# A change to a kernel

A Trainium2 kernel in raw Bass. Each change is traced through the code before it is run; then its result is given, and at the end why.

## The inputs

From the reference program:

~~~python
D_MODEL = 2048
BATCH = 1
SEQ = 256
DEPTH = 1
A_HEADS = 16
A_KV_HEADS = 4
A_HEAD_DIM = 64
A_GROUP = A_HEADS // A_KV_HEADS
WINDOW = 128
A_BLOCK = 128
A_Q_WIDTH = A_HEADS * A_HEAD_DIM
A_KV_WIDTH = A_KV_HEADS * A_HEAD_DIM
N_BUCKETS = 32
MAX_DISTANCE = 128
B_HEADS = 4
B_KEY_DIM = 128
B_VAL_DIM = 256
B_QK_WIDTH = B_HEADS * B_KEY_DIM
B_V_WIDTH = B_HEADS * B_VAL_DIM
B_GATE_RANK = 16
B_GATE_TAU = 16.0
B_CHUNK = 64
D_FF = -(-(8 * D_MODEL) // (3 * 256)) * 256
EPS = 1e-6
NEG_INF = -1e30
IN_SPLITS = (A_Q_WIDTH, A_KV_WIDTH, A_KV_WIDTH,
             B_QK_WIDTH, B_QK_WIDTH, B_V_WIDTH, B_GATE_RANK, B_V_WIDTH,
             D_MODEL, D_MODEL)
IN_WIDTH = sum(IN_SPLITS)
CHUNK = 64
Q_BLOCK = 128
ROPE_THETA = 500000.0
N_MEM = 256
MLA_HEADS = 8
MLA_NOPE = 128
MLA_ROPE = 64
MLA_V = 128
MLA_Q_LORA = 512
MLA_KV_LORA = 256
DSA_HEADS = 8
DSA_HEAD_DIM = 128
DSA_ROT = DSA_HEAD_DIM // 4
IDX_HEADS = 16
IDX_DIM = 64
IDX_ROT = IDX_DIM // 4
TOPK_MAX = 256
X_HEADS = 4
def setup_inputs(seed=0):
    out = dict(first_inputs(seed))
    for name, value in second_inputs(seed + 1).items():
        if name != "x":
            out[name + "_2"] = value
    return out
def setup_inputs(seed=0):
    import zlib
    import numpy as np
    out = dict(_drawn_inputs(seed))
    spreads = {}
    factors = {'sinks': 4.952,
     'gla_norm_g': 3.458,
     'g_cq_2': 8.0,
     'g_ckv_2': 8.0,
     'g_cross_2': 8.0,
     'g_mem_2': 8.0,
     'g_mlp_2': 9.563,
     'g_final_2': 7.934}
    for name, (base, spread) in spreads.items():
        noise = np.random.default_rng([zlib.crc32(name.encode()), seed]).standard_normal(out[name].shape)
        drawn = base * np.exp(spread * noise) if base else spread * noise
        out[name] = __import__('jax').numpy.asarray(drawn.astype(out[name].dtype))
    for name, factor in factors.items():
        out[name] = (out[name] * factor).astype(out[name].dtype)
    return out
~~~

## The kernel

This version passes the check below. Parts that the changes do not touch are left out, as marked.

~~~python
from contextlib import ExitStack
import numpy as np
import concourse.bass as bass
from concourse import mybir
F32 = mybir.dt.float32
F32R = mybir.dt.float32r
I32 = mybir.dt.int32
ALU = mybir.AluOpType
ACT = mybir.ActivationFunctionType
X = mybir.AxisListType.X
P = 128
SEQ, D = 256, 2048
NT = SEQ // P
DC = D // P
# ... lines 15 to 22 left out
G_HEADS, G_KEY, G_VAL, G_RANK, CHUNK = 4, 128, 256, 16, 64
# ... lines 24 to 27 left out
TOPK = 64
TWO_PI = 2 * np.pi
TWO_PI_PARTS = (6.28125, float(np.float16(TWO_PI - 6.28125)), float(TWO_PI - 6.28125 - float(np.float16(TWO_PI - 6.28125))))
PI_BELOW = float(np.nextafter(np.float32(np.pi), np.float32(0)))
ROUND = 1.5 * 2.0 ** 23
C_HEADS, C_DIM = 4, 128
D_FF1, D_FF2 = 5632, 8192
PLAN = "001S010S11S01"
SEVENS = 3
OWN_PLACE = (0, 2)
NEAR, FAR, START, EARLY = "near", "far", "start", "early"
def sevens(n, plans, home=NEAR, ring=((), ()), sums="pool", lhs="hT", by="pool"):
    return dict(n=n, plans=plans, home=home, ring=ring, sums=sums, lhs=lhs, by=by)
DOWN = sevens((4, 4), ("00101101S01S01S01S01", "0010S101S010S10S1101"), ring=((1, 3), (1, 3)), sums="dve")
# ... lines 42 to 47 stand in the diff
def pair_tiles():
    k, s, out = [0, 0], 0, []
    plain = (0, 4, 5, 6, 7)
    for x in PLAN:
        if x == "S":
            s += 1
            out += [(0, s, 0), (1, s, 1)]
        else:
            b = int(x)
            out.append((b, plain[k[b]], None))
            k[b] += 1
    return out
PAIRS = pair_tiles()
SEVEN_AT = [i for i, x in enumerate(PAIRS) if x[2] == 0]
APART = [SEVEN_AT[q] + h for q in OWN_PLACE for h in range(2)]
IN_RING = [sum(k % RING == s for k in range(16) if k not in APART) for s in range(RING)]
FIRST_AT, LAST_AT = ([[i for i, x in enumerate(PAIRS) if x[0] == b and x[2] is None][j] for b in range(2)] for j in (0, -1))
IN1_GLOW = 3 * COLS + 4 * COLS
IN1_OBG = IN1_GLOW + G_RANK
IN1_GA = IN1_OBG + G_HEADS * G_VAL
IN1_GB = IN1_GA + D
# ... lines 69 to 103 left out
for j in range(4):
    if j:
        xp(f"x{j}", "x", 512 * j, 128, 4, "xT", 4 * j, "gain")
    xp(f"mem{j}", "mem", 512 * j, 128, 4, "memT", 4 * j, "split")
    xp(f"u{j}", "u", 512 * j, 128, 4, "xT", 4 * j, "split")
    xp(f"merged{j}", "merged", 512 * j, 128, 4, "xT", 4 * j, "split")
xp("x0a", "x", 0, 128, 2, "xT", 0, "gain")
xp("x0b", "x", 256, 128, 2, "xT", 2, "gain")
xp("ak", "qkva", 1024, 128, 2, "akT", 0, "halves")
for j in range(2):
# ... lines 114 to 116 left out
    xp(f"yb{j}", "gla", 512 * j, 128, 4, "yT", 8 + 4 * j, "split")
xp("glow", "glow", 0, 16, 1, "glowT", 0, "dve")
xp("gq", "gla", 0, 128, 4, "gqT", 0, "act")
xp("gk", "gla", 512, 128, 4, "gkT", 0, "act")
# ... lines 121 to 125 left out
for j in range(2):
    xp(f"mq{j}", "mq", j, 128, 4, "mqT", 4 * j, "act")
    xp(f"mk{j}", "mkv", j, 128, 4, "mkT", 4 * j, "act")
    xp(f"a{j}", "mout", 512 * j, 128, 4, "xT", 4 * j, "split")
    xp(f"sq{j}", "dsa", 512 * j, 128, 4, "sqT", 4 * j, "act")
    xp(f"sk{j}", "dsa", 1024 + 512 * j, 128, 4, "skT", 4 * j, "dve")
    xp(f"s{j}", "dsa", 512 * j, 128, 4, "xT", 8 + 4 * j, "split")
# ... lines 133 to 147 left out
GROUP0 = {k: [g[0] for g in GROUPS].index(k) for k in "AMSC"}
NGROUPS = {k: sum(g[0] == k for g in GROUPS) for k in "AMSC"}
def attention_slots(kind):
    a, n = GROUP0[kind], NGROUPS[kind]
    slots = []
    for j in range(n + 2):
# ... lines 154 to 158 left out
        slots.append(slot)
    return slots
NORM_OF = {"w_k_cross_2": 0, "w_v_cross_2": 0, "w_in": 1, "w_ffn_gate": 2, "w_ffn_up": 2, "w_in_2": 4, "w_q_cross_2": 5,
           "w_up_2": 6}
def make_block(w, k0, kc, c0, n, lhs, l0, evac, arg=0, needs=(), turn=0):
    return dict(w=w, k0=k0, kc=kc, c0=c0, n=n, lhs=lhs, l0=l0, evac=evac, arg=arg, needs=needs, norm=NORM_OF.get(w), ahead=0, turn=turn,
# ... lines 165 to 170 left out
def block_pair(w, k0, kc, c0, needs, turn, plan, group, between={}, to=None):
    what, arg = to or ("add", c0)
    b = [make_block(w, k0, kc, c0 + 512 * j, 512, group["lhs"], 0, what, arg + 512 * j, needs, turn) for j in range(2)]
    if to:
        for x in b:
            x["own"] = True
    plain = [k for k in range(kc // CK) if not 1 <= k <= group["n"]]
    k, q, out, part, tiles = [0, 0], 0, [], 0, 0
    for x in plan:
        if x == "S":
            assert min(k) >= 1 and max(k) < len(plain)
            at = [n for n, y in enumerate(out) if y[0] in ("tile", "seven")]
            out[at[-1]:at[-1]] = [("half", h, q, group) for h in range(2)]
            i = at[-2] + (out[at[-2]][0] == "seven")
            out[i:i] = [("summed", sum(y[0] == "tile" for y in out[i:]), q, group)]
            out.append(("seven", b[0], b[1], q, group))
            q += 1
            continue
        j = int(x)
        out.append(("tile", dict(b[1], ahead=1) if j and k[0] < len(plain) else b[j], plain[k[j]]))
        k[j] += 1
        out += between.get(tiles, ())
        tiles += 1
        if q == group["n"] and part < 4:
            out.append(("shared_to", b[0], b[1], group) if to else ("shared", c0, part, group))
            part += 4 if to else 1
        if k[j] == len(plain):
            out.append(("evac", b[j], (0, 1)))
    assert k == [len(plain)] * 2 and q == group["n"], (plan, k, q)
    return out, [("shared", c0, p, group) for p in range(part, 4)]
def both(name):
    return [("T", name, t) for t in range(NT)]
def weave(dense, slots, every):
    out, slots, n, given = [], list(slots), 0, 0
    for s in dense:
        out.append(s)
        if s[0] == "tile":
            n += 1
            if n >= every * (given + 1) and slots:
                out += slots.pop(0)
                given += 1
    for s in slots:
        out += s
    return out
def tile_apart(s):
    return [("part", s[1], s[2], t) for t in range(NT)]
def weave_before_lower(dense, slots):
    out, slots = [], list(slots)
    for s in dense:
        if s[0] == "tile" and slots:
            out += [s + ("lower later",)] + slots.pop(0) + [("lead_lo",)]
        else:
            out.append(s)
    for s in slots:
        out += s
    return out
# ... lines 227 to 230 left out
def into_norm(n, blocks, turns):
    out = []
    for j, b in enumerate(blocks):
# ... lines 234 to 243 left out
def group_of(plan, half, turn, kc):
    first = (CK + turn) % kc
    assert first + CK * max(plan["n"]) <= kc
    return dict(n=plan["n"][half], summed=max(plan["n"]), l0=first, home=plan["home"], ring=plan["ring"][half], sums=plan["sums"],
                lhs=plan["lhs"], by=plan["by"], clear=None)
def with_sums(steps, group, units):
    first = [i for i, s in enumerate(steps) if s[0] == "summed"][0]
    i = [n for n, s in enumerate(steps[:first]) if s[0] == "tile"][-1]
    return [("h_sums", group, units)] + steps[:i] + [("h_split", group)] + steps[i:]
def schedule():
    S = []
    w = lambda c0, n, evac, arg=0, needs=(): block_steps("w_in", 0, DC, c0, n, "xT", 0, evac, arg, needs)
    T = lambda j, t: ("T", f"x{j}", t)
    ssq = lambda n, j: [("ssq", n, j, t) for t in range(NT)]
    roots = lambda n: [("rstd", n, t) for t in range(NT)]
    first = w(0, 512, "qkva", 0, {0: "x0a", 1: "x0b", 2: "x1", 4: "x2", 6: "x3"})
    part = lambda k, t: ("part", first[0][1], k, t)
    S += [("warm", 0), ("gain_T",), T("0a", 0), ("lead",), ("warm", 1), T("0a", 1), ("lead",), part(0, 0), part(0, 1)]
    S += [T("0b", 0), T("0b", 1), ("lead",), part(1, 0), T(1, 0), part(1, 1), T(1, 1), ("lead",)]
    S += [part(2, 0), T(2, 0), part(2, 1), T(2, 1), ("lead",), ("lead",)]
    g = group_of(QKV, 0, 0, DC)
    S += weave(first[3:], [[T(3, 0)] + ssq(1, 0), [T(3, 1)] + ssq(1, 1), ssq(1, 2), ssq(1, 3) + roots(1), [("h_sums", g, 0)]], 1)
    S += [("half_rms",)]
    S += block_pair("w_in", 0, DC, 512, (), 0, QKV["plans"][0], g, {1: [("bias_row",), ("h_split", g)]}, ("qkva", 512))[0]
    dense = []
    output_gate = [w(IN1_OBG + c0 - skip, n + skip, "obg", c0) for c0, n, skip in ((0, 384, G_RANK), (384, 320, 0), (704, 320, 0))]
    dense += output_gate[0]
# ... lines 271 to 278 stand in the diff
    slots += [[("state", h)] for h in (0, 2)]
    slots += [[("gla_att", t), ("gla_gain", t)] for t in range(NT)]
    slots += [[("gla_out", 0, 0)], [("gla_out", 0, 2)], [("gla_squares", 0), ("gla_out", 1, 0)], [("gla_root", 0), ("gla_out", 1, 2)]]
# ... lines 282 to 290 stand in the diff
        S += weave(block_steps("w_proj_b", 0, 8, 512 * j, 512, "yT", 8, "merge", 512 * j, ("yb0", "yb1") if not j else ()),
                   [[("h_sums", g[0], 0)] if j == 3 else [], both(f"merged{j - 1}")] if j else [], 1)
    S += [("load_x",), ("gain", 2)]
    merged = tuple(f"merged{j}" for j in range(4))
    one, rest = block_pair("w_out", 0, DC, 0, merged, 0, OUT["plans"][0], g[0], {0: [("h_split", g[0])], 3: both("merged3")})
    two, more = block_pair("w_out", 0, DC, 1024, (), 0, OUT["plans"][1], g[1],
                           {0: rest[:1], 1: rest[1:], 6: pieces_of_norm(2, 0), 8: pieces_of_norm(2, 1), 9: both("u0"), 11: both("u1")})
    assert not more
    S += one + two + pieces_of_norm(2, 2) + pieces_of_norm(2, 3)
    def down(w, k0, turn, units, more, *last):
        needs = (None,) * (6 - len(last)) + last
        g = [group_of(DOWN, half, turn, 24) for half in range(2)]
        one, rest = block_pair(w, k0, 24, 0, needs, turn, DOWN["plans"][0], g[0], {4 - i: both(x) for i, x in enumerate(last[::-1])})
        two, left_over = block_pair(w, k0, 24, 1024, (), turn, DOWN["plans"][1], g[1], {1 + i: [x] for i, x in enumerate(rest)})
        return with_sums(one, g[0], units) + two + left_over + [("sums_back",)] * more
    gate = lambda j, needs=(): ("w_ffn_gate", 0, DC, 512 * j, 512, "xT", 0, "silu", 0, needs)
    up = lambda j: block_steps("w_ffn_up", 0, DC, 512 * j, 512, "xT", 0, "glu", 0)
    first = make_block(*gate(0, U_NEEDS))
    S += after_tiles([("tile", first, k) for k in range(8)], {0: roots(2), 1: both("u2"), 2: both("u3")}) + [("evac", first, (0, 1))]
    S += [("x_sums",)] + weave(up(0), [[], [("angles",)], [], [], [("x_split",)]], 1) + [("swiglu_up", 0, 6)]
    S += down("w_ffn_down", 0, 0, 4, True, "glu6")
    S += [("swiglu_up", 5, 6, "apart"), ("gain", 3), ("gain", 4)]
    g = group_of(REST_GLU, 0, 4, 20)
    norms = [pieces_of_norm(3, j) for j in range(4)]
    one, rest = block_pair("w_ffn_down", 24, 20, 0, hidden_needs("glu5", 5), 4, REST_GLU["plans"][0], g, {4: both("glu5")})
# ... lines 316 to 318 left out
    w = lambda c0, n, evac, arg=0: block_steps("w_in_2", 0, DC, c0, n, "xT", 0, evac, arg)
    S += out_of_norm(3, make_block("w_in_2", 0, DC, IN2_CQ, 416, "xT", 0, "c", 0, U_NEEDS))
    S += weave(w(IN2_CQ + 416, 416, "c", 416), [[("norm_x", j, t)] for j in range(4) for t in range(NT)], 1)
    S += [("c_squares",)]
    dense = []
    for j in range(3):
        dense += w(IN2_QI + 368 * j, 368, "idx", 368 * j)
    S += weave(dense, [[("c_root",)], [("c_norm",)], [("key_zeros",), ("rope", "kr")], [], both("cq"), both("ckv"), both("kr")], 2)
    S += [("rope", "idx")]
    dense = []
    for j in range(4):
        dense += block_steps("w_qb_2", 0, 4, 384 * j, 384, "cT", 0, "mq", 384 * j, () if j else ("cq",))
    for j in range(4):
        dense += block_steps("w_kvb_2", 0, 2, 512 * j, 512, "cT", 4, "mkv", 512 * j, () if j else ("ckv",))
    dense += [("rope", "mq")]
    for j in range(5):
        dense += w(IN2_QD + 512 * j, 512, "dsa", 512 * j)
        dense += [("rope", "dsa")] * (j == 3)
    slots = [[], [], []] + [both(f"iq{j}") for j in range(2)] + [both("ik")]
    slots += [[("idx", t, h)] for t in range(NT) for h in range(0, I_HEADS, 2)]
    slots += [both(f"mk{j}") for j in range(2)] + [both(f"mq{j}") for j in range(2)] + [both("mr")]
    rounds = [("topk", t, r) for t in range(NT) for r in range(TOPK // 8)]
    slots += [m + rounds[2 * i:2 * i + 2] for i, m in enumerate(attention_slots("M"))]
    S += weave(dense, slots, 1)
    S += weave(w(IN2_QD + 2560, 512, "dsa", 2560), [[], [], [], [], both("a0"), both("a1")], 1)
    dense = []
    for j in range(4):
        dense += block_steps("w_out_2", 0, 8, 512 * j, 512, "xT", 0, "add", 512 * j, () if j else ("a0", "a1"))
    slots = [both("sq0") + both("sk0")] + [both("sq1") + both("sk1")] + attention_slots("S") + [both("s0"), both("s1")]
    S += weave_before_lower(dense, slots)
    S += [("gain", 5)]
    steps = into_norm(5, [make_block("w_out_2", 8, 8, 512 * j, 512, "xT", 8, "add", 512 * j, () if j else ("s0", "s1"))
# ... lines 351 to 353 left out
    S += [("mem_gain",)] + weave(steps, [[], [], [], load(0), load(1), [m[0]] + load(2), [m[1]] + load(3), [m[2]], [], [], [m[3]], [],
                                         [m[4]], [m[5]], [], [m[6]]], 1)
    k = block_steps("w_k_cross_2", 0, DC, 0, 512, "memT", 0, "ckv", 0, ("mem0", "mem1", "mem2", "mem3"))
    S += weave(k, [roots(5), both("u3"), ssq(0, 0), [m[7]] + ssq(0, 1), ssq(0, 2), ssq(0, 3) + roots(0)], 1)
    S += weave(block_steps("w_q_cross_2", 0, DC, 0, 512, "xT", 0, "cqo", 0, U_NEEDS), [[], both("ck"), [("gain", 6)]], 1)
    g = GROUP0["C"]
    values = [s for c0 in (0, 256) for s in block_steps("w_v_cross_2", 0, DC, c0, 256, "memT", 0, "ckv", 512 + c0)]
    values = values[:-2] + tile_apart(values[-2]) + values[-1:] + [("lead",)]
    S += weave(values, [[("T", "cqq", 0)], [("T", "cqq", 1)], [("scores", g)], [], [("scores", g + 1)], [("probs_T", g)], [("scores", g + 2)],
# ... lines 363 to 371 left out
    relu = lambda j, needs=(): ("w_up_2", 0, DC, 512 * j, 512, "xT", 0, "relu2", j % 2, needs)
    S += out_of_norm(6, make_block(*relu(0, U_NEEDS)))
    S += [("x_sums",)] + weave(block_steps(*relu(1)), [[], [], [], [], [("x_split",)]], 1)
# ... lines 375 to 377 left out
    g = group_of(REST_RELU, 0, 8, 16)
    norms = [pieces_of_norm(7, j) for j in range(3)]
    one, rest = block_pair("w_down_2", 48, 16, 0, (None, None, "relu3", "relu4"), 8, REST_RELU["plans"][0], g,
# ... lines 381 to 384 left out
    last = make_block("w_down_2", 48, 16, 1536, 512, "hT", 0, "add", 1536, (), 8)
    S += [("tile", last, k) for k in range(8 - LEAD)]
    for t in range(NT):
        S += [("part", last, k, t) for k in range(8 - LEAD, 8)]
        S += [("evac", last, (t,)), ("ssq", 7, 3, t), ("rstd", 7, t)]
# ... lines 390 to 393 left out
UNIT_STEPS = ("T", "probs_T", "bias_row", "gate_z", "gate_sum", "gate_decay", "state", "gla_att",
              "gla_out", "idx")
def number(steps):
    out, shapes, wrote, seen, apart, sevenths, held = [], {}, {}, {}, set(), {}, {}
    c = dict(tile=0, lead=0, block=0, unit=0, split=0, hidden=0, seven=0, places=0, group=0, added=0, kept=0, back=0, after=2, relus=0, silus=0, sums=0, squares=0, root=0, gained=0, owned=0, sigs=0, gates=0)
    ahead = 0
    for s in steps:
# ... lines 401 to 403 left out
        if kind in ("tile", "part"):
# ... lines 405 to 411 left out
            at["last"] = k == tiles_in(b) - 1
# ... lines 413 to 420 left out
            at["summed"] = held.get(at["tile"] - RING)
        elif kind == "lead":
            c["lead"] += 1
        elif kind in ("x_split", "h_split"):
            c["sums"] += 1
            c["kept"] += kind == "x_split"
        elif kind == "seven":
            q, group = s[3], s[4]
            own = q not in group["ring"]
            assert own or c["tile"] % RING < RING - 1
            for h in range(2):
                sevenths[c["tile"]] = (h, c["places"] if own else None, group["home"])
                if own:
                    apart.add(c["tile"])
                else:
                    at["summed", h] = held.get(c["tile"] - RING)
# ... lines 437 to 533 left out
def build(nc, t_in, out):
    SCHEDULE, TILES, LAST_UNIT, SHAPES, LANDED, SEVENTHS = schedule()
    ctx = ExitStack()
    with ctx:
# ... lines 538 to 550 left out
        sums = put("sums", [P, 9, NT, 4])
# ... lines 552 to 558 left out
        xT = (put("xT_hi", [P, DC, SEQ], F32R), put("xT_lo", [P, DC, SEQ], F32R))
# ... lines 560 to 566 left out
        sigB = put("sigB", [P, NT, D], at=X0)
        sigA = arena("sigA", [P, NT, D], 0)
# ... lines 569 to 572 left out
        gla = arena("gla", [P, NT, 2048], 36)
        SH = 52
# ... lines 575 to 587 left out
        state = arena("state", [P, G_HEADS, G_VAL], SH + 28)
# ... lines 589 to 611 left out
        N, M = max(DOWN["n"]), max(REST_GLU["n"] + REST_RELU["n"])
# ... lines 613 to 617 left out
        HOME = {NEAR: dict(b_sum=b_sum, b_hi=b_sum_hi, b_lo=b_sum_lo, raw=s_raw, whole=h_whole, sum=h_sum, hi=h_sum_hi, lo=h_sum_lo,
# ... lines 619 to 672 left out
        acc = [[ctx.enter_context(nc.psum_tensor(f"acc{p}{t}", [P, 512], F32)) for t in range(NT)] for p in range(2)]
# ... lines 674 to 710 left out
        mean_ready, rstd_ready = sem("mean_ready"), sem("rstd_ready")
# ... lines 712 to 717 left out
        gq_ready, gk_ready = sem("gq_ready"), sem("gk_ready")
# ... lines 719 to 740 left out
        def block_read(eng, b, t):
            eng.wait_ge(acc_free[b % 2][t], b // 2 + 1)
# ... lines 743 to 760 left out
        BLOCK = {}
# ... lines 762 to 766 left out
        LHS = dict(memT=memT, xT=xT, yT=yT, cT=cT, coT=coT, hT=hT, aqT=aqT, iqT=iqT, mrT=mrT, akT=akT, ikT=ikT, krT=krT)
        DST = dict(glowT=glowT, gqT=gqT, gkT=gkT, mqT=mqT, mkT=mkT, sqT=sqT, skT=skT, ckT=ckT, cqT=cqT)
        SRC.update(hb0=hb[:, 0], hb1=hb[:, 1])
# ... lines 770 to 817 left out
        def left(b, nth, t):
            what, arg, n, ac = b["evac"], b["arg"], b["n"], acc[nth % 2][t]
# ... lines 820 to 878 left out
        def _(sp):
# ... lines 880 to 887 left out
            for s, at in SCHEDULE:
                i = at["tile"]
                if s[0] == "tile" or s[0] == "part" and s[3] == 0:
# ... lines 891 to 897 left out
                    if at["summed"]:
                        sp.wait_ge(b_summed, at["summed"])
# ... lines 900 to 905 left out
                elif s[0] == "seven":
# ... lines 907 to 914 left out
                    for h in range(2):
                        c = s[1 + h]["c0"]
                        src = t_in[b["w"]][r:r + CK * P, c:c + 512]
                        if own:
                            sp.dma_start(HOME[group["home"]]["raw"][:, h], src.rearrange("(c p) n -> p c n", p=P)).then_inc(s_landed[h], 16)
                        else:
                            if at["summed", h]:
                                sp.wait_ge(b_summed, at["summed", h])
# ... lines 923 to 949 left out
        def _(pool):
# ... lines 951 to 971 left out
            def rotate(which, t):
# ... lines 973 to 980 left out
                for dst, a, b in zip(tmp, (x1, x2, x2, x1), (cos, sin, cos, sin)):
                    last = pool.tensor_tensor(dst, a, b, ALU.mult)
                after(last)
                pool.tensor_tensor(x1, tmp[0], tmp[1], ALU.subtract)
                last = pool.tensor_tensor(x2, tmp[2], tmp[3], ALU.add)
                last.then_inc(roped[which], 1)
# ... lines 987 to 997 left out
            def b_sums(T, m0, p0, q, r):
                k, m = SEVEN_AT[q], 2 * (m0 + q)
                B = seven_weights(q)
# ... lines 1001 to 1004 left out
            for s, at in SCHEDULE:
# ... lines 1006 to 1068 left out
                elif s[0] == "gate_sum":
                    t = s[1]
                    pool.wait_ge(decay_exp, t + 1)
                    pool.tensor_tensor(gla[:, t, 0:512], gla[:, t, 0:512], eb[:, t, :], ALU.mult).then_inc(gq_ready, 1)
                elif s[0] == "gate_keys":
                    units_read(pool, LAST_UNIT["gate_sum", 1])
                    for t in range(NT):
                        pool.tensor_tensor(gla[:, t, 512:1024], gla[:, t, 512:1024], enb[:, t, :], ALU.mult).then_inc(
# ... lines 1077 to 1094 left out
                elif s[0] == "evac" and s[1]["evac"] == "merge":
                    j = s[1]["arg"] // 512
                    for t in range(NT):
# ... lines 1098 to 1100 left out
                        pool.tensor_tensor(sigA[:, t, c], sigA[:, t, c], sigB[:, t, c], ALU.add).then_inc(
# ... lines 1102 to 1115 left out
                elif s[0] == "x_split":
                    pool.wait_ge(a_lo_split, at["sums"] + 1)
                    for i, v in enumerate((a_sum_hi, a_sum_lo)):
                        pool.dma_start(keep_sums[i], v[:].bitcast(F32).rearrange("p j i q -> p (j i q)")).then_inc(sums_kept, 16)
                elif s[0] == "h_sums" and s[1]["by"] == "pool":
                    _, group, units = s
                    home = HOME[group["home"]]
# ... lines 1123 to 1131 left out
                elif s[0] == "summed" and s[3]["sums"] == "pool":
                    m, home = 2 * at["seven"], HOME[s[3]["home"]]
                    group_landed(pool, s, at)
                    pool.wait_ge(b_lo_split, m + 2)
                    pool.wait_ge(x_summed, at["sums"])
                    if s[2] == 0 and s[3]["clear"]:
                        pool.wait_ge(tile_done, s[3]["clear"])
                    B = group_weights(s, at)
                    pool.tensor_tensor(home["b_sum"][:, 0:2], B[:, 2:4], B[:, 0:4:2], ALU.subtract).then_inc(b_summed, 1)
# ... lines 1141 to 1168 left out
        def _(act):
# ... lines 1170 to 1177 left out
            def lead(i):
                if i in SEVENTHS:
                    h, place, home = SEVENTHS[i]
# ... lines 1181 to 1201 left out
            for s, at in SCHEDULE:
                U, B = at["unit"], at["block"]
# ... lines 1204 to 1208 left out
                elif s[0] == "half":
                    h, m, home = s[1], at["seven"], HOME[s[3]["home"]]
                    act.wait_ge(b_summed, 2 * m + h + 1)
                    if h == 0:
                        act.wait_ge(seven_done, m + 1)
                        act.wait_ge(a_lo_split, at["sums"])
                    act.activation(home["b_hi"][:, 2 * h:2 * h + 2], home["b_sum"][:, 2 * h:2 * h + 2], ACT.Copy).then_inc(b_hi_split, 1)
# ... lines 1216 to 1224 left out
                elif s[0] == "x_split":
                    act.wait_ge(x_summed, at["sums"] + 1)
                    act.activation(a_sum_hi[:], a_sum[:], ACT.Copy).then_inc(a_hi_split, 1)
                elif s[0] == "h_split":
                    home, v = HOME[s[1]["home"]], slice(0, s[1]["summed"])
                    act.wait_ge(x_summed, at["sums"] + 1)
                    act.activation(home["hi"][:, :, v], home["sum"][:, :, v], ACT.Copy).then_inc(a_hi_split, 1)
# ... lines 1232 to 1238 left out
                elif s[0] == "gain_T":
                    act.wait_ge(gain_turned, 1)
                    act.activation(gain_T[:], psO[:, 0, 0:DC], ACT.Copy).then_inc(gain_T_ready, 1)
                elif s[0] == "ssq":
# ... lines 1243 to 1255 left out
                    act.activation(unwanted[:], src[:, t, c], ACT.Square, accum_out=sums[:, n, t, j:j + 1]).then_inc(squares, 1)
                    if n == 3:
                        act.wait_ge(x_gained, 2 * j + t + 1)
                        act.wait_ge(squares, at["squares"] + 1)
                        act.activation(unwanted[:], u[:, t, c], ACT.Square, accum_out=sums[:, 8, t, j:j + 1]).then_inc(
# ... lines 1261 to 1284 left out
                elif s[0] == "evac":
                    b, what, arg, n = B, s[1]["evac"], s[1]["arg"], s[1]["n"]
                    last = at["tile"] - 1
# ... lines 1288 to 1297 left out
                    elif what == "ckv":
                        acc_ready(act, b, 0, last)
                        norm_known(act, 0, at["root"])
                        act.activation(ckv[:, arg // 512, 0, arg % 512:arg % 512 + n], ac[0][:, 0:n], ACT.Copy, scale=over_rms(0, 0)).then_inc(
# ... lines 1302 to 1325 left out
                    elif what in ("sigA", "sigB"):
# ... lines 1327 to 1329 left out
                        for t in range(NT):
                            acc_ready(act, b, t, last)
                            act.activation(buf[:, t, arg:arg + 512], ac[t][:], ACT.Tanh, scale=stat[:, 6 + t:7 + t]).then_inc(
# ... lines 1333 to 1369 left out
                elif s[0] == "gla_out" and s[2] == 0:
                    act.wait_ge(unit_done, U + 1)
                    act.activation(gla[:, s[1], 0:512], bank[U % 2][:], ACT.Copy).then_inc(unit_free[U % 2], 1)
# ... lines 1373 to 1451 left out
        def _(pe):
# ... lines 1453 to 1503 left out
            def source_ready(name, t, at):
# ... lines 1505 to 1539 left out
                elif src == "mq":
                    for j in range(4):
                        block_read(pe, BLOCK["mq", 384 * j], t)
# ... lines 1543 to 1545 left out
                elif src == "mkv":
                    for j in range(4):
                        block_read(pe, BLOCK["mkv", 512 * j], t)
# ... lines 1549 to 1554 left out
                elif name == "ck":
                    block_read(pe, BLOCK["ckv", 0], t)
                elif name == "cqq":
                    block_read(pe, BLOCK["cqo", 0], t)
                elif name in ("co0", "co1"):
                    pe.wait_ge(out_done, GROUP0["C"] + 2 * (name == "co1") + t + 1)
            def pair_products(out, lhs, pair, t, keys, g, nk, terms=(0, 1, 2)):
                q = slice(t * P, (t + 1) * P)
                for m in terms:
                    a, k = ((0, 0), (1, 0), (0, 1))[m]
                    ins = pe.matmul(out[:, :, 0:nk], lhs[a][:, pair, q], keys[k][:, g, :, 0:nk], start=m == 0, stop=m == 2)
                return ins
            LAST_T = {"A": "ak", "M": "mr", "S": "sk1", "C": "cqq"}
            for s, at in SCHEDULE:
                U, B = at["unit"], at["block"]
# ... lines 1570 to 1574 left out
                if s[0] == "seven":
                    q, group = s[3], s[4]
                    home = HOME[group["home"]]
                    pe.wait_ge(a_lo_split, at["sums"])
                    seven_products(at["tile"], at["seven"], at["group"], LHS[group["lhs"]], group["l0"] + CK * q, [v[:, :, q] for v in (home["hi"], home["lo"])],
                                   (home["b_hi"], home["b_lo"]), B, ((U + 1) // 2, 0, U % 2), q == 0, q == group["n"] - 1, 0)
                elif s[0] in ("tile", "part"):
# ... lines 1582 to 1584 left out
                    if at["tile"] == 0:
                        t = s[3]
                        pe.wait_ge(hi_split, 1)
                        for a in range(2):
                            for c in range(CK):
                                pe.matmul(acc[0][t][:, 0:b["n"]], xT[a][:, c, t * P:(t + 1) * P], w_hi[:, 0, c, 0:b["n"]],
                                          start=a + c == 0, stop=False)
                        pe.wait_ge(lo_split, 1)
                        for c in range(CK):
                            ins = pe.matmul(acc[0][t][:, 0:b["n"]], xT[0][:, c, t * P:(t + 1) * P], w_lo[:, 0, c, 0:b["n"]],
# ... lines 1595 to 1599 left out
                    dense_tile(at["tile"], B % 2, B // 2 if B >= 2 else None, LHS[b["lhs"]],
                               b["l0"] + (CK * k + b["turn"]) % (b["kc"] if b["turn"] else 128),
                               min(CK, b["kc"] - CK * k), b["n"], k == 0, at["last"], ts=(0, 1) if s[0] == "tile" else s[3:])
# ... lines 1603 to 1606 left out
                elif s[0] == "gain_T":
                    pe.wait_ge(ident_in, 16)
                    pe.wait_ge(gain_rows_in, 16)
                    pe.transpose(psO[:, 0, 0:DC], gain_rows[:], ident[0:DC, 0:DC]).then_inc(gain_turned, 1)
# ... lines 1611 to 1615 left out
                elif s[0] == "scores":
# ... lines 1617 to 1632 left out
                    if kind != "A":
                        lhs, keys = {"M": (mqT, mkT), "S": (sqT, skT), "C": (cqT, ckT)}[kind]
                        for i in range(2):
                            ins = pe.matmul(psS[:, i, 0:nk], lhs[:, h + i, t * P:(t + 1) * P], keys[:, h + i, 0:nk],
# ... lines 1637 to 1646 left out
                elif s[0] == "output":
# ... lines 1648 to 1651 left out
                    if kind == "C":
# ... lines 1653 to 1655 left out
                        for tt in range(NT):
                            block_read(pe, BLOCK["ckv", 512 + 128 * h], tt)
                    elif g:
                        pe.wait_ge(out_done, g)
                    if kind == "M" and g == GROUP0["M"]:
                        for j in range(4):
                            for tt in range(NT):
                                block_read(pe, BLOCK["mkv", 512 * j], tt)
                    if kind == "S" and g == GROUP0["S"]:
                        for j in range(6):
                            for tt in range(NT):
                                block_read(pe, BLOCK["dsa", 512 * j], tt)
# ... lines 1668 to 1677 left out
                elif s[0] == "gate_z":
                    t = s[1]
                    units_read(pe, LAST_UNIT["glow", 1])
                    pe.matmul(ps[:], glowT[0:17, 0, t * P:(t + 1) * P], gup[0:17, :], start=True, stop=True).then_inc(
                        unit_done, 1)
                elif s[0] == "gate_sum":
                    t = s[1]
                    pe.wait_ge(la_ready, t + 1)
                    pe.matmul(ps[:], tri[:, 0], la[:, t, :], start=True, stop=True).then_inc(unit_done, 1)
                elif s[0] == "gate_decay":
                    for h in range(G_HEADS):
                        for t, c0 in ((0, C_DNI), (1, C_IND)):
                            ins = pe.matmul(ps[:, 2 * h:2 * h + 2], la[:, t, h * P:(h + 1) * P], cst[:, c0:c0 + 2],
                                            start=t == 0, stop=t == 1)
                    ins.then_inc(unit_done, 1)
                elif s[0] == "state":
                    h = s[1]
                    pe.wait_ge(gk_ready, 1)
                    for i in range(2):
                        v0 = 1024 + (h + i) * G_VAL
                        ins = pe.matmul(ps[:, i * G_VAL:(i + 1) * G_VAL], gla[:, 0, 512 + (h + i) * P:512 + (h + i + 1) * P],
                                        gla[:, 0, v0:v0 + G_VAL], start=True, stop=True)
                    ins.then_inc(unit_done, 1)
                elif s[0] == "gla_att":
                    t = s[1]
                    units_read(pe, LAST_UNIT["gk", 1])
                    m = t * P + MID
                    for h in range(G_HEADS):
                        pe.matmul(ps[0:MID, h * P:h * P + MID], gkT[:, h, t * P:m], gqT[:, h, t * P:m], start=True, stop=True,
                                  skip_group_check=True)
                    for h in range(G_HEADS):
                        ins = pe.matmul(ps[:, h * P + MID:(h + 1) * P], gkT[:, h, t * P:(t + 1) * P], gqT[:, h, m:m + MID],
                                        start=True, stop=True, skip_group_check=True)
                    ins.then_inc(unit_done, 1)
                elif s[0] == "gla_out":
                    t, h = s[1], s[2]
                    if s[1:] == (0, 0):
                        units_read(pe, U - 1)
                    for i in range(2):
                        o = slice(i * G_VAL, (i + 1) * G_VAL)
                        v0 = 1024 + (h + i) * G_VAL
                        ins = pe.matmul(ps[:, o], attT[:, t, h + i, :], gla[:, t, v0:v0 + G_VAL], start=True, stop=t == 0)
                        if t:
                            ins = pe.matmul(ps[:, o], gqT[:, h + i, P:2 * P], state[:, h + i, :], start=False, stop=True)
# ... lines 1722 to 1730 left out
                elif s[0] in ("swiglu_up", "relu2_up"):
                    glu, n = loop_of(s)
                    T, m0, h2 = at["tile"], at["seven"], at["hidden"]
                    assert U % 2 == 0
# ... lines 1735 to 1739 left out
                    pe.wait_ge(a_lo_split, at["sums"])
                    def body(r, turns, first):
                        for k, (b, pair, seven) in enumerate(PAIRS):
                            p, free = (B + b) % 2, (B + b) // 2 + r
                            if seven == 0:
                                q = SEVEN_AT.index(k)
                                if first and q == 0 and at["back"]:
                                    pe.wait_ge(sums_back, 32 * at["back"])
                                seven_products(T + k, m0 + q, G0, xT, CK * pair, [v[:, :, pair - 1] for v in (a_sum_hi, a_sum_lo)],
                                               (b_sum_hi, b_sum_lo), B, (U // 2 if turns else before, 1, 0) if glu else (U // 2 + 2, 2, 0),
                                               q == 0, q == SEVENS - 1, r)
                            elif seven is None:
                                dense_tile(T + k, p, free, xT, CK * pair, CK, 512, k == FIRST_AT[b], k == LAST_AT[b], r * 16)
# ... lines 1753 to 1766 left out
        def _(dve):
# ... lines 1768 to 1772 left out
            def lead(i):
# ... lines 1774 to 1777 left out
                if i in SEVENTHS:
                    h, place, home = SEVENTHS[i]
                    raw_ = w_raw[:, slot] if place is None else HOME[home]["raw"][:, h]
# ... lines 1781 to 1798 left out
            for i, s in enumerate((b_lo_split, b_lo_split, shared_read, seven_done)):
                dve.memset(stat[:, 120 + i:121 + i], 1.0).then_inc(s, 1)
            def mean(c0, n, *widths, by=1.0):
                for i, width in enumerate(widths):
                    v = stat[:, c0 + i * n:c0 + (i + 1) * n]
                    ins = dve.tensor_scalar(v, v, by / width, by * EPS, ALU.mult, ALU.add)
# ... lines 1805 to 1810 left out
            for s, at in SCHEDULE:
                U, B = at["unit"], at["block"]
# ... lines 1813 to 1816 left out
                elif s[0] == "ssq":
                    _, n, j, t = s
                    c = slice(512 * j, 512 * j + 512)
                    if n == 3:
                        if (j, t) == (0, 0):
                            dve.wait_ge(gain_in[3], 16)
                        block_read(dve, at["block"], t)
# ... lines 1824 to 1828 left out
                elif s[0] == "rstd":
# ... lines 1830 to 1832 left out
                    ins = dve.tensor_tensor_reduce(sums[:, n, t], sums[:, n, t], ones, 1.0 / D, EPS, ALU.mult, ALU.add,
                                                   stat[:, c:c + 1])
                    if n == 3:
                        after(dve.tensor_tensor_reduce(sums[:, 8, t], sums[:, 8, t], ones, 1.0 / D, 0.0, ALU.mult, ALU.add,
# ... lines 1837 to 1893 left out
                elif s[0] == "evac":
                    b, what, arg, n = B, s[1]["evac"], s[1]["arg"], s[1]["n"]
                    last = at["tile"] - 1
# ... lines 1897 to 1903 left out
                    elif what == "ckv":
                        acc_ready(dve, b, 1, last)
                        norm_known(dve, 0, at["root"])
                        dve.tensor_scalar(ckv[:, arg // 512, 1, arg % 512:arg % 512 + n], ac[1][:, 0:n], over_rms(0, 1), None, ALU.mult).then_inc(
# ... lines 1908 to 1953 left out
                elif s[0] == "summed":
                    m, sum_ = at["seven"], HOME[s[3]["home"]]["b_sum"]
                    B = group_weights(s, at)
                    if s[3]["sums"] == "dve":
                        group_landed(dve, s, at)
                        dve.wait_ge(x_summed, at["sums"])
# ... lines 1960 to 1966 left out
                elif s[0] == "half":
                    h, m, home = s[1], at["seven"], HOME[s[3]["home"]]
                    v, sum_ = slice(2 * h, 2 * h + 2), home["b_sum"]
                    dve.wait_ge(b_hi_split, 2 * m + h + 1)
                    dve.tensor_tensor(home["b_lo"][:, v], sum_[:, v], home["b_hi"][:, v].bitcast(F32), ALU.subtract).then_inc(b_lo_split, 1)
                elif s[0] == "shared":
                    _, c0, part, group = s
# ... lines 1974 to 2005 left out
                elif s[0] == "x_split":
                    dve.wait_ge(a_hi_split, at["sums"] + 1)
                    dve.tensor_tensor(a_sum_lo[:], a_sum[:], a_sum_hi[:].bitcast(F32), ALU.subtract).then_inc(a_lo_split, 1)
                elif s[0] == "h_sums" and s[1]["by"] == "dve":
                    _, group, units = s
                    home, src, l0, n = HOME[group["home"]], LHS[group["lhs"]], group["l0"], group["summed"]
# ... lines 2012 to 2020 left out
                elif s[0] == "h_split":
                    home, v = HOME[s[1]["home"]], slice(0, s[1]["summed"])
                    dve.wait_ge(a_hi_split, at["sums"] + 1)
# ... lines 2024 to 2096 left out
                elif s[0] == "gla_out" and s[2] == 2:
                    dve.wait_ge(unit_done, U + 1)
                    dve.tensor_copy(gla[:, s[1], 512:1024], bank[U % 2][:]).then_inc(unit_free[U % 2], 1)
# ... lines 2100 to 2163 left out
                elif s[0] == "c_norm":
                    dve.wait_ge(rstd_ready, at["c_root"] + 1)
                    dve.wait_ge(gcq_in, 32)
                    for i, (c0, n) in enumerate(((0, 512), (512, 256))):
                        for t in range(NT):
                            v = c_sb[:, t, c0:c0 + n]
                            dve.scalar_tensor_tensor(out=v, in0=v, scalar=stat[:, 66 + 2 * i + t:67 + 2 * i + t],
                                                     in1=gcq[:, c0:c0 + n], op0=ALU.mult, op1=ALU.mult).then_inc(c_normed, 1)
# ... lines 2172 to 2259 left out
~~~

## The check

Each version is built for the chip and then run in the instruction-level simulator with its race detector on. The run must end, and the outputs must be finite and agree with the reference within bounds. A version can fail by a data race, a semaphore race, a deadlock, NaN or inf, wrong values, a read of memory that it has not written, or a refusal by the build. The simulator fills memory that was never written with NaN and refuses most reads of bytes that still belong to an earlier tile.

## Change 1, to the kernel above

~~~diff
--- before.py
+++ after.py
@@ -42,6 +42,7 @@
 REST_GLU = sevens((3,), ("00101101S01S01S01",), home=FAR, ring=((1,),), sums="dve")
 REST_RELU = sevens((2,), ("00110101S01S01",), home=FAR, ring=((1,),), sums="dve")
 QKV = sevens((3,), ("0011S01S01S01",), home=START, ring=((0, 1, 2),), sums="dve", lhs="xT", by="dve")
+SIG_A = sevens((2,), ("00001111S01S01",), home=EARLY, ring=((0, 1),), sums="dve", lhs="xT", by="dve")
 SIG_B = sevens((3,), ("0011S01S01S01",), home=EARLY, ring=((0, 1, 2),), sums="dve", lhs="xT", by="dve")
 OUT = sevens((3, 2), ("0011S01S01S01", "0011S01S000111"), home=EARLY, ring=((0, 1, 2), (0, 1)), sums="dve", lhs="xT", by="dve")
 FETCHES = (0, 1, 2, 3, 4, 5, 8, 6, 7, 9, 10, 11, 12, 13, 14, 15)
@@ -271,8 +272,6 @@
     for j in range(4):
         dense += w(1536 + 512 * j, 512, "gla", 512 * j)
     dense += output_gate[1] + output_gate[2]
-    for j in range(2):
-        dense += w(IN1_GA + 512 * j, 512, "sigA", 512 * j)
     slots = [both(f"aq{j}") for j in range(2)] + [both("ak")] + attention_slots("A")
     slots += [both("glow"), [("gate_z", 0), ("gate_z", 1)], [], [("gate_log",)], [], [("gate_sum", 0)], [("gate_sum", 1)],
               [("gate_decay",)], both("gq"), [("gate_keys",)], both("gk")]
@@ -282,9 +281,20 @@
     slots += [[("gla_norm", 0), ("gla_squares", 1)], [("gla_root", 1)], [("gla_norm", 1)]]
     slots += [both("ya0"), both("ya1"), both("yb0"), both("yb1")]
     g = group_of(SIG_B, 0, 0, DC)
-    S += weave(dense, slots + [[("h_sums", g, 0)]], 1.38)
-    for i, (c0, name) in enumerate(((IN1_GA + 1024, "sigA"), (IN1_GB, "sigB"), (IN1_GB + 1024, "sigB"))):
-        S += block_pair("w_in", 0, DC, c0, (), 0, SIG_B["plans"][0], g, {} if i else {1: [("h_split", g)]}, (name, 1024 * (i != 1)))[0]
+    state = slots.index([("state", 0)])
+    slots[state:state] = [[]] * 9
+    gla_norm = slots.index([("gla_norm", 0), ("gla_squares", 1)])
+    slots[gla_norm:gla_norm] = [[]] * 4
+    S += weave_before_lower(dense, slots[:56])
+    last = slots[56:]
+    assert len(last) <= 7, len(last)
+    g = group_of(SIG_A, 0, 0, DC)
+    g["summed"] = 3
+    S += block_pair("w_in", 0, DC, IN1_GA, (), 0, SIG_A["plans"][0], g,
+                    {**{i: x for i, x in enumerate(last)}, len(last): [("h_sums", g, 0), ("h_split", g)]}, ("sigA", 0))[0]
+    g = group_of(SIG_B, 0, 0, DC)
+    for c0, name, arg in ((IN1_GA + 1024, "sigA", 1024), (IN1_GB, "sigB", 0), (IN1_GB + 1024, "sigB", 1024)):
+        S += block_pair("w_in", 0, DC, c0, (), 0, SIG_B["plans"][0], g, {}, (name, arg))[0]
     g = [group_of(OUT, half, 0, DC) for half in range(2)]
     for j in range(4):
         S += block_steps("w_proj_a", 0, 8, 512 * j, 512, "yT", 0, "gate_a", 512 * j, ("ya0", "ya1") if not j else ())
~~~

### Trace

1. Hunks in order.
 - Hunk 1 adds `SIG_A = sevens((2,), ("00001111S01S01",), home=EARLY, ring=((0, 1),), ...)`: two sevenths, both in the weight ring, in the EARLY home.
 - Hunk 2 drops two `sigA` block pieces (columns IN1_GA and IN1_GA+512) from `dense`.
 - Hunk 3 pads `slots` with 9 and then 4 empty entries, replaces `weave(..., 1.38)` by `weave_before_lower(dense, slots[:56])`, moves the remaining slots into the `between` map of a new `block_pair` with `to=("sigA", 0)`, moves `h_sums`/`h_split` there, and runs the three SIG_B pairs with empty `between`.
 - Touched: tile order, unit order over two PSUM banks, acc banks, b_sum of EARLY, x_summed/a_lo_split counts, and the sigA arena against gla and its neighbours.

2. Does the plan string parse in `block_pair`? With kc=16 and CK=2 (the fetch of x0a covers 2 chunks; eight tiles a block), there are 8 tiles. `plain = [k for k in range(8) if not 1 <= k <= 2]` = 0,3,4,5,6,7, so six. "00001111S01S01" has zeros 4+1+1 = 6 and ones 6. At the first S, k=[4,4]: `min(k) >= 1 and max(k) < 6` holds. At the second S, k=[5,5] holds. After the last "01", k=[6,6] and q=2 equals n. The final assert holds.

3. Position of the inserted items. At the first S, `at` lists 8 tiles; `out[at[-1]:at[-1]]` puts the halves before the eighth tile. `i = at[-2]` is the seventh tile's index, and `summed` goes before it, with the count of tiles in `out[i:]` equal to 2. So the order is tiles 1..6, summed, tile 7, halves, tile 8, seven 0. The `between` entries of tile index j follow tile j, so entries 0..5 come before summed, entry 6 follows tile 7, and entry 7 follows tile 8.

4. Where does the h_sums/h_split entry fall? Key `len(last)`, at most 7. The number of slots has to be counted. `attention_slots("A")` has n+2 entries, n = NGROUPS["A"], and GROUPS sits in omitted lines. A_HEADS=16 with two query tiles gives 32 head-tiles; pairs of heads (`h + i`, i in 0..1) give n = 16, so 18 slots.
 Count: aq 2, ak 1, attention 18 = 21. The glow line: glow, gate_z, [], gate_log, [], gate_sum 0, gate_sum 1, then gate_decay, gq, gate_keys, gk = 11, total 32. State 2 = 34. gla_att 2 = 36. gla_out 4 = 40. The line just above the visible part of hunk 3 is out of sight in the diff (between `slots += [[("gla_out"...` and `slots += [[("gla_norm"...`), but the hunk headers put at most one line there: old line 281 starts the second hunk, with "gla_norm" as its first context line, and the first hunk ends at 277+... near 279. The omission is small.
 gla_norm line 3 = 43, ya/yb 4 = 47. Plus 13 padding = 60. With 56 taken, `last` has about 4, which matches ya0, ya1, yb0, yb1. The assert allows up to 7.

5. Does the dense list hold enough tiles? output_gate 3 blocks + gla 4 blocks = 7 blocks of 8 tiles = 56 tiles. `slots[:56]` supplies exactly one slot per tile. The number 56 agrees, so each tile becomes `s + ("lower later",)`, then the slot, then `("lead_lo",)`, with no leftover.

6. Does the "lower later" form serve any tile? `weave_before_lower` is already applied to the w_out_2 blocks. The tuple form is ("tile", block, k, "lower later"). The DVE lead is delayed to `lead_lo` after the slot's DVE work. Risk: the slot's DVE work waits for a PE step which itself stands after a dense tile needing this DVE lead. PE order: tile i, slot i, tile i+1. DVE: slot i, then the lead of a tile LEAD ahead. Slot i's DVE work waits on PE units of slot i, which PE reaches after tile i; tile i needs leads delivered at earlier steps. So the wait is satisfied provided the lead runs at least one tile ahead. The relation lies in omitted lines; LEAD exceeds one, since the prologue issues several leads. No cycle from what is printed.

7. Producer and consumer order in the slots. The first slots, aq0/aq1, now come after tile 0 and tile 1 of `dense`. They transpose "qkva" columns, whose blocks come earlier in `S`. The SIG_B-like QKV pair before evacuates with ("qkva", 512), so block evacs are already issued. The ak source at column 1024 is covered by the pair (512..1535). In order.

8. The gla data dependence. `dense` order: output_gate[0] (tiles 0-7), gla 0..3 (tiles 8-39), gates 1 and 2 (tiles 40-55). glow is slot 21, after the first block's eighth tile: the first block has `n + skip` with G_RANK columns and evacuates glow at tile 8. Good. gate_sum 0 is at slot 26; the Pool writes `gla[:, t, 0:512]` multiplied by eb. That needs the gla 0 evac, tile 15. Good. gate_keys, slot 30, reads gla 512:1024, from the block ending at tile 23. Good.
 gk is slot 31. Then state originally would be at slot 32, with v at columns 1024.. from gla blocks 2 and 3 ending at tiles 31 and 39. State h=0 reads `1024 + 0..511`, block 2; h=2 reads 1536.., block 3, ended by tile 39. With 9 blanks state 0 goes to slot 41, state 2 to slot 42. In `weave_before_lower` slot 41 stands after tile 41; the gla 3 evac stands after tile 39. So both are evacuated before. The blanks are evidently for this, and without them PE would wait on an evac issued later.

9. What follows: gla_att slots 43, 44; gla_out slots 45-48; four blanks 49-52; gla_norm 0 at 53, gla_root 1 at 54, gla_norm 1 at 55. Total 56, so `last` = ya0, ya1, yb0, yb1 = 4, consistent with step 4. Does gla_norm need the obg blocks? The output gate blocks end at tile 47 (0..703) and tile 55 (704..1023). gla_norm 0 is at slot 53, after tile 53, while the third gate's evac follows tile 55. The DVE or Pool step gla_norm 0 could multiply by obg before the evac. The slots come after the tile, and the evac comes after tile 55 and before slot 55? In the dense list, block_steps gives 8 tiles then evac; `weave_before_lower` puts slot 55 and lead_lo directly after tile 55, then evac. So all gla_norm steps, slots 53..55, precede the last obg evac in program order.

10. Does gla_norm read obg? Its code is omitted. gla normalisation, gain and output gate must meet somewhere: step names gla_gain (slots 43-44, with gla_att), gla_norm, and evac "obg". In the old order, the 1.38 weave put slot n at tile about 1.38(n+1); gla_norm at old slot 40 stood near tile 57, after the 56 gate and gla tiles, out of 72 tiles. gla_gain t at old slots 34, 35 stood near tile 49, before the third gate's evac. So gla_gain there cannot have been all of obg unless a cross-engine wait holds it for the evac. If gla_norm multiplies by obg, the old order held it after 56 tiles: slot 40 is given when n >= 1.38*41 = 56.58, so tile 57, just past the last gate's evac.

11. Does that closeness make the new order faulty? If gla_norm on DVE waits for an obg evac produced on ACT, ordering across engines is safe: ACT reaches the evac later, and DVE waits. It deadlocks only if ACT's evac depends on DVE steps behind gla_norm. The evac needs tile 55 done by PE; tile 55 needs DVE leads (w_lo). Leads run LEAD tiles ahead: at slot 53, DVE has completed lead_lo for tile 52+LEAD. With gla_norm 0 after tile 53, tiles 54 and 55 are already led if LEAD >= 3. The evac on DVE itself, if obg is shared by ACT and DVE like "ckv", would stand behind gla_norm on DVE and hang there. The left-out lines decide which engine evacuates obg.
 The 4 blanks before gla_norm, tuned with 9 before state, place gla_norm at 53..55; the number 56 then leaves exactly the y transposes. A tuned author could instead have picked six blanks if the evac were needed. Also the gla 3 block shows the author clearing a dependence by blanks.

12. Can gla_norm's gate use be located elsewhere? In the printed code gla_out copies go to `gla[:, s[1], 0:512]` and `512:1024`, ya/yb transpose from "gla" for yb. yb's source must include norm, gain and gate, so the gate acts in gla_gain, in gla_norm, or in the obg evac. gla_gain at 43-44 stands before gates 1 and 2 even complete (47, 55), and in the old order tile ~49 also preceded the gate at 56, so gla_gain might act on obg only via a cross-engine wait. This remains open.

13. Does the first seven's data stand in time? h_sums with g["summed"] = 3 sits at `between[4]`, after the fifth tile. h_split follows in the same slot. summed for seven 0 comes before tile 7, after it, in order. On DVE, summed uses `x_summed, at["sums"]`; halves on ACT wait `a_lo_split, at["sums"]`, with `sums` counted at h_split. Only one h_sums for four groups, so `at["sums"]` stays constant; SIG_B's g has the same l0 (`first = CK`) and the same home EARLY with summed covering 3. So `home["hi"][:, :, 0:3]` is valid for SIG_B's q=0..2. `h_split` reads `s[1]["summed"]`, 3. Good.

14. May the EARLY home be written at that time? Its buffers may overlap the arena of attention or gate data. Earlier h_sums sat in the last slot, after yb1; now it also follows `last`. Same successors: y transposes then sums. The raw halves for ring places are not used. The `b_sum` for seven 0 is after h_sums. Allocation of home lines is omitted.

15. sigA arena: `arena("sigA", ..., 0)` spans 16 KiB at 0..16; gla at 36..52. sigA columns 0..1023 are now written after the attention; before, they were written during `dense`, earlier relative to slots. Later is safer. The evac on `shared_to` goes through evac code with `own` true, already run for sigA 1024.

16. Ring rule: `assert own or c["tile"] % RING < RING - 1` at each seven. RING is in omitted lines. The seventh uses two places; the tile count before it changed. Old: 72 dense tiles + SIG_B: sevens each add two tiles, three pairs of 10 plain + 6 = 16. New: 56 + pair of 12 plain + 4 = 16, also equal to 72 before SIG_B. So SIG_B's parity is unchanged. For SIG_A, the seven tile indices relative to its start are 8 and 12, against SIG_B's 4, 8 and 12 (0011, seven 2, 01, seven 2, 01, seven): SIG_B's start is 16 later. The QKV pair also starts 8 after zero, with sevens at 12, 16, 20. All even; if RING is even, a place at RING-1 is impossible. With RING=4, even indices pass.

17. acc parity: a pair uses two blocks, and dense lost two blocks while the pair adds two, so B stays. PE order "00001111": the zeros of b[0] and the ones of b[1], `ahead` set for j=1 while k[0] < 6; it is a form already used. acc_free for both banks is needed from the fifth tile; the prior blocks' evacs precede. Unit parity: `T` etc. count is unchanged, and `seven_products` uses `(U+1)//2, 0, U%2` with the same wait. At SIG_A's sevens, yb1 is already past (between index 3), so the same U as before.

18. Weighing. Plan, tile count, the 56 slots, ring parity, sums reuse and unit parity close. The one open place is gla_norm at slots 53-55 before the third obg evac, deciding lines left out; the worst case would be a wait cycle on DVE. The padding looks matched to the dependences (state at 41 behind tile 39), and the gate product can act on another engine or with the merged evac. The riskiest new access for the pass is the state read of gla columns 1536.., closed by slot 42 standing after the tile-39 evac. The forecast is a pass, with a hang as the alternative.

Verdict before the run: it passes the check (chance of passing: 66 in 100).

### Result

The version failed with a data race.

~~~text
RaceCondition: Single-core race (core 0)
READ(gla_67) without proper synchronization with prior op WRITE(gla_67) which is Activation instruction #201, but this READ is only synchronized with Activation instructions through #200.
Prior Instruction I-3279 : ACT Activation wait:S[rstd_ready]>=2 out=[dt.float32@gla_67_set+1536:[[4096, 128], [1, 512]]] in=[dt.float32@acc10_set:[[512, 128], [1, 512]], 0, dt.float32@stat_50_set+4:[[128, 128], [1, 1]], 0] func=ActivationFunctionType.Copy  update:S[acc10_free]++1
Current Instruction I-8570 :  PE Matmult wait:S[gk_ready]>=1 out=[dt.float32@unit1_set:[[512, 128], [1, 256]]] in=[dt.float32@gla_67_set+1536:[[4096, 128], [1, 256]], dt.float32@gla_67_set+768:[[4096, 128], [1, 128]]] start_tensor_calc=True stop_tensor_calc=True tile_size=(128, 128) tile_position=(0, 0) 
~~~

## Trying a fix

The PE matmul in the message is `state` with h=2, i=0: `v0` is 1536 and its keys start at 768. It waits only for `gk_ready`, which does not cover ACT #201, the t=0 evacuation of `gla` columns 1536 to 2047 from acc10. That block is tiles 32 to 39, so its bank is awaited only at tile 48. Step 8 placed the state at slot 42 and took program order across engines for synchronisation. Likely a three-tile lead covered ACT's evacuation only from tile 43; the old 1.38 weave put this state after 47 tiles, the nine blanks after 43. Each state needs its own value block awaited. `block_read` on that block's accumulator supplies this without relying on slot positions. The later `gla_out` reads follow on PE.

~~~diff
--- before.py
+++ after.py
@@ -1704,4 +1704,5 @@
                     h = s[1]
                     pe.wait_ge(gk_ready, 1)
+                    block_read(pe, BLOCK["gla", 1024 + h * G_VAL], 0)
                     for i in range(2):
                         v0 = 1024 + (h + i) * G_VAL
~~~

For h=0 and h=2 the keys are 1024 and 1536, the blocks read at t=0. The evacuation increments the awaited `acc_free` itself, so the reported read is ordered. ACT reaches that evacuation before slots 41 and 42 and needs tile 39 and `rstd_ready` 2, which is reached early, so no cycle arises. The block after next, which increments the same count again, ends later on PE. The remaining risks are an unprinted `BLOCK` entry and the placement of `gla_norm` before the last output-gate evacuation, which this race could have hidden. Chance of passing: 68 in 100.

The patched version deadlocked.

~~~text
DeadlockException: Deadlock detected!
simulate(): machine quiescent with 8 timeline(s) still parked — deadlock:
  Core 0: DVE waits for PL, PL waits for ACT, ACT waits for PE, PE waits for DVE.
  The program has branches, so an instruction said to be still to come may never run.
  Core 0: DVE is stuck at I-20436 (EventSemaphore, just before kernel.py:2120): rstd_ready (Sem162) is 2 and must be >= 3. PL I-2142 (TensorTensor, kernel.py:981) would add 1, but comes 3 instructions after I-2136, where PL is stuck; 14 more instructions would add to it.
  Core 0: PL is stuck at I-2136 (TensorTensor, kernel.py:1102): acc10_free (Sem112) is 4 and must be >= 5. ACT I-5030 (Activation, kernel.py:1317) would add 1, but comes 945 instructions after I-3360, where ACT is stuck; 49 more instructions would add to it.
[cut]
~~~

### A second try, on top of the first

The race is gone; it hid this second fault. Pool waits for `acc10_free` 5. Counting blocks puts the third output gate at block 9, which is bank 1, count 5. The stuck Pool step is likely `gla_gain`, with `gla_root` 0 behind it; DVE waits for that root's `rstd_ready` 3, likely in `gla_norm` 0. Steps 9 and 11 named the danger: `gla_norm` fills slots 53 to 55, before the evacuation after tile 55. The old weave gave it after 57 tiles, so four blanks are too few. It must open at slot 56. Seven slots would then remain and push `h_sums` to key 7, behind `summed` and the halves. Joining the four transposes in pairs leaves five and puts it at key 5, before `summed`. The message is cut after Pool's line.

~~~diff
--- before.py
+++ after.py
@@ -285,7 +285,7 @@
     slots[state:state] = [[]] * 9
     gla_norm = slots.index([("gla_norm", 0), ("gla_squares", 1)])
-    slots[gla_norm:gla_norm] = [[]] * 4
+    slots[gla_norm:gla_norm] = [[]] * (56 - gla_norm)
     S += weave_before_lower(dense, slots[:56])
-    last = slots[56:]
+    last = slots[56:-4] + [slots[-4] + slots[-3], slots[-2] + slots[-1]]
     assert len(last) <= 7, len(last)
     g = group_of(SIG_A, 0, 0, DC)
~~~

`gla_norm` 0 now follows the first tile of the `sigA` pair, the 57th as before the change, so the gate evacuation precedes it on every engine. The transposes keep their order and end before the sevenths, with unit parity unchanged. `h_sums` and `h_split` still follow them and precede `summed`. Left-out waits, the reuse of the early home or a third hidden fault in the new pair remain the risks. Chance of passing: 71 in 100.

The patched version passed the check.

The race left after the first try and the deadlock after the second; the patched version was not run on a chip. The awaited evacuation now precedes each `state` read, so the patch cures. For h=0 the wait repeats the one that tile 40 implies. Both waits are for t=0 alone, so "The later `gla_out` reads follow on PE" covers t=0 only. The values that `gla_out` reads for t=1 are likely ordered by the bank waits at tiles 40 and 48, the last of them just before slot 48. The three-tile lead, `gla_gain` and `gla_norm` as the stuck steps are guesses at left-out lines. The message is cut before the lines of ACT and PE, so it does not show which DVE work behind the stuck step the gate's evacuation needs. The separate transposes are given up. The merged slots and `h_sums` at key 5 were never tested alone.

## Why change 1 failed

The architecture page of the Trainium skill says that the engines run in parallel and are ordered only by semaphores; a place in the step list orders nothing between them. Before the change `weave(..., 1.38)` put `gk` after 45 tiles, past the evacuation at 40. ACT copies out the `gk` units, so the unit-bank wait before each state product likely carried the order too. With `gk` after tile 31 that cover is gone. A chip is exposed as well: PE may read stale values (not run).

The second fault has its own rule. An engine that waits for an evacuation must not hold back, directly or through another engine, the work from which that evacuation follows. The old weave met it by giving `gla_norm` after the last gate's evacuation had been issued.

The trace in hindsight. Step 8 went wrong: "So both are evacuated before." It took ACT's place in the step list for completion before PE's read, though it saw that the padding existed for this dependence. Its further claim that without the blanks "PE would wait on an evac issued later" is false too: the printed state branch has no wait on any gla evacuation. Step 18 then named exactly this read as riskiest and closed it by position again. Step 4 also misread a hunk header, without harm: the `gla_norm` line is old line 282, the first of the third hunk, and no line above it is out of sight, so its count of slots stands.

The printed code was enough to doubt the order, though not to settle it, since the unit-bank wait is left out: `pe.wait_ge(gk_ready, 1)`, Pool's products on the key columns in `gate_keys`, `B // 2 if B >= 2` passed to `dense_tile`, which ties a bank to the block two later, and `gk` at slot 31 before tiles 32 to 39.

The suspicion in steps 9 to 12 was sound, and the run of the first try bore it out: with the race gone, the wait for the last gate's accumulator closed a cycle through DVE. Step 10 had already worked out that the old order stood just past that evacuation. Step 11 erred in naming six blanks as enough for it: six put `gla_norm` 0 at slot 55, which by step 9 still precedes the evacuation, and seven are needed. Step 18 let it go because "the padding looks matched to the dependences". In the patched version the padding runs to slot 56, and the check passes.

To carry over. When steps are re-spaced in a static schedule across several engines, name for each moved read the semaphore wait that covers each producer's write. Being later in the step list orders nothing between engines, and re-spacing the steps may remove an order that some unrelated wait supplied. For each moved wait, check also that the step it waits for does not depend on work queued behind it.
